# A change to a kernel

A Trainium2 kernel in Tile. Each change is traced through the code before it is run; then its result is given, and at the end why.

## The inputs

From the reference program:

~~~python
D_MODEL = 1024
BATCH = 1
SEQ = 2048
DEPTH = 1
DEC_BATCH = 8
DEC_SEQ = 1
PAST_LEN = 4096
PAGE_SIZE = 128
HEAD_DIM = 64
N_HEADS = D_MODEL // HEAD_DIM
KV_HEADS = N_HEADS // 4
GROUP = N_HEADS // KV_HEADS
Q_W = N_HEADS * HEAD_DIM
KV_W = KV_HEADS * HEAD_DIM
WINDOW = 128
BLK = WINDOW
N_BUCKETS = 32
MAX_EXACT = N_BUCKETS // 2
MAX_DIST = WINDOW
ATT_SCALE = HEAD_DIM ** -0.5
RNN_W = D_MODEL
N_BLOCKS = 16
BLOCK_W = RNN_W // N_BLOCKS
CONV_W = 4
LRU_C = 8.0
EPS = 1e-6
NEG = -1e30
SPLITS = (Q_W, KV_W, KV_W, Q_W, RNN_W, RNN_W, D_MODEL, D_MODEL)
IN_W = sum(SPLITS)
kernel_name = 'hybrid_swa_sink_rglru_gated_merge_step'
_drawn_inputs = setup_inputs
def setup_inputs(seed: int = 0) -> dict:
    key = jax.random.key(seed)
    ks = jax.random.split(key, 28)
    f32 = jnp.float32
    nrm = lambda k, s, sc: jax.random.normal(k, s, f32) * sc
    W = min(WINDOW, PAST_LEN)
    a8 = jax.random.uniform(ks[22], (DEPTH, RNN_W), f32, minval=0.9, maxval=0.999)
    s = a8 ** (1.0 / LRU_C)
    lam = jnp.log(s) - jnp.log1p(-s)
    return {
        'x_prompt': nrm(ks[0], (BATCH, SEQ, D_MODEL), 1.0),
        'x_sample': nrm(ks[1], (DEC_BATCH, DEC_SEQ, D_MODEL), 1.0),
        'cache_k': nrm(ks[2], (DEPTH, DEC_BATCH, W, KV_HEADS, HEAD_DIM), 1.0),
        'cache_v': nrm(ks[3], (DEPTH, DEC_BATCH, W, KV_HEADS, HEAD_DIM), 1.0),
        'state_conv': nrm(ks[4], (DEPTH, DEC_BATCH, CONV_W - 1, RNN_W), 1.0),
        'state_h': nrm(ks[5], (DEPTH, DEC_BATCH, RNN_W), 0.5),
        'c_prompt': nrm(ks[6], (BATCH, D_MODEL), 1.0),
        'c_sample': nrm(ks[7], (DEC_BATCH, D_MODEL), 1.0),
        'rel_table': nrm(ks[8], (N_BUCKETS, N_HEADS), 0.5),
        'norm_g': 1.0 + nrm(ks[9], (DEPTH, D_MODEL), 0.02),
        'w_ada': nrm(ks[10], (DEPTH, D_MODEL, 3 * D_MODEL), 0.5 * D_MODEL ** -0.5),
        'b_ada': nrm(ks[11], (DEPTH, 3 * D_MODEL), 0.01),
        'w_in': nrm(ks[12], (DEPTH, D_MODEL, IN_W), D_MODEL ** -0.5),
        'q_norm_g': 1.0 + nrm(ks[13], (DEPTH, HEAD_DIM), 0.02),
        'k_norm_g': 1.0 + nrm(ks[14], (DEPTH, HEAD_DIM), 0.02),
        'sinks': nrm(ks[15], (DEPTH, N_HEADS), 0.5),
        'w_conv': nrm(ks[16], (DEPTH, CONV_W, RNN_W), CONV_W ** -0.5),
        'b_conv': nrm(ks[17], (DEPTH, RNN_W), 0.01),
        'w_rg_a': nrm(ks[18], (DEPTH, N_BLOCKS, BLOCK_W, BLOCK_W), BLOCK_W ** -0.5),
        'b_rg_a': nrm(ks[19], (DEPTH, RNN_W), 0.01),
        'w_rg_x': nrm(ks[20], (DEPTH, N_BLOCKS, BLOCK_W, BLOCK_W), BLOCK_W ** -0.5),
        'b_rg_x': nrm(ks[21], (DEPTH, RNN_W), 0.01),
        'lru_lambda': lam,
        'w_proj_attn': nrm(ks[23], (DEPTH, Q_W, D_MODEL), Q_W ** -0.5),
        'w_proj_rnn': nrm(ks[24], (DEPTH, RNN_W, D_MODEL), RNN_W ** -0.5),
        'w_out': nrm(ks[25], (DEPTH, D_MODEL, D_MODEL), D_MODEL ** -0.5),
    }
def setup_inputs(seed=0):
    import zlib
    import numpy as np
    out = dict(_drawn_inputs(seed))
    spreads = {}
    factors = {'rel_table': 4.781,
     'norm_g': 3.062,
     'b_ada': 2.823,
     'q_norm_g': 8.0,
     'k_norm_g': 2.911,
     'sinks': 64.0,
     'b_rg_a': 43.23,
     'b_rg_x': 28.704,
     'b_conv': 4.168}
    for name, (base, spread) in spreads.items():
        noise = np.random.default_rng([zlib.crc32(name.encode()), seed]).standard_normal(out[name].shape)
        drawn = base * np.exp(spread * noise) if base else spread * noise
        out[name] = __import__('jax').numpy.asarray(drawn.astype(out[name].dtype))
    for name, factor in factors.items():
        out[name] = (out[name] * factor).astype(out[name].dtype)
    return out
~~~

## The kernel

This version passes the check below. Parts that the changes do not touch are left out, as marked.

~~~python
import heapq
import math
from contextlib import ExitStack
import numpy as np
import concourse.bass as bass
import concourse.tile as tile
from concourse import mybir
from concourse.masks import make_identity
from concourse._compat import with_exitstack
F32 = mybir.dt.float32
F32R = mybir.dt.float32r
I32 = mybir.dt.int32
# ... lines 13 to 33 left out
def tile_hybrid_step(ctx: ExitStack, tc: tile.TileContext, x_prompt, x_sample, cache_k, cache_v, state_conv,
# ... lines 35 to 51 left out
    V, A, G_, T_, ld = (Pinned(e) for e in (nc.vector, nc.scalar, nc.gpsimd, nc.tensor, nc.sync))
# ... lines 53 to 59 left out
    pg = ctx.enter_context(tc.tile_pool(name="pg", bufs=3, space=PSUM))
# ... lines 61 to 63 left out
    def nm(s):
        cnt[0] += 1
        return f"{s}_{cnt[0]}"
    class Ring:
        def __init__(self, pool, tag, n):
            self.pool, self.tag, self.idle, self.held = pool, tag, list(range(n)), {}
        def get(self, shape, dt=F32):
            i = self.idle.pop(0)
# ... lines 72 to 76 left out
    def free(*ts):
        for t in ts:
            r = rings[id(t) in rings[1].held]
            r.idle.append(r.held.pop(id(t))[1])
# ... lines 81 to 85 left out
        return pg.tile([P, 512], F32, tag="g", name=nm("pg"))
# ... lines 87 to 106 left out
            i2 = V.tensor_tensor(lo, src, hi.bitcast(F32), op=ALU.subtract)
            if pin:
                tc.keep_in_program_order(i1)
                tc.keep_in_program_order(i2)
            free(src)
            for k in range(512 // c):
                out.append((hi[:, k * c:(k + 1) * c], lo[:, k * c:(k + 1) * c], (hi, lo)))
        return out
    def drop(ws):
        seen = set()
        for w in ws:
            if id(w[2][0]) not in seen:
                seen.add(id(w[2][0]))
                free(*w[2])
    def raw_u128(w, col):
        return load_raw([[(lambda r: r.rearrange("p (k c) -> p k c", c=128),
                           w[h * 512:h * 512 + 512, col:col + 128].rearrange("(k p) c -> p k c", p=P))]
                         for h in range(2)])
    def load_u128_pair(w, Gp, j):
        return load_raw([[(lambda r, gg=gg: r.rearrange("p (k c) -> p k c", c=128)[:, :, gg * 64:gg * 64 + 64],
                           w[h * 512:h * 512 + 512, gg * 256 + Gp * 512 + j * 64:gg * 256 + Gp * 512 + j * 64 + 64]
                           .rearrange("(k p) c -> p k c", p=P)) for gg in range(2)] for h in range(2)])
    def half_srcs(rows, cols):
        out = []
        for h in range(2):
            srcs, o = [], 0
            for c0, n in cols:
                srcs.append((lambda r, o=o, n=n: r.rearrange("p (k c) -> p k c", c=256)[:, :, o:o + n],
                             rows[h * 256:h * 256 + 256, c0:c0 + n].rearrange("(k p) c -> p k c", p=P)))
                o += n
            out.append(srcs)
        return out
    def load_half(rows, cols, pin=False):
        return split_raw(load_raw(half_srcs(rows, cols)), 256, pin)
    def load_u256(w, cols):
        return load_half(w[0:512, :], cols) + load_half(w[512:1024, :], cols)
    def col(xs, k, c0, n):
        t, o = xs[k][c0 // 512], c0 % 512
        return t[:, 0, o:o + n], t[:, 1, o:o + n]
    def gemm_a(ps, wu, xs, c0):
        for k in range(KT):
            wh, wl, _ = wu[k]
            xh, xl = col(xs, k, c0, P)
            T_.matmul(ps[:, :256], xh, wh, start=(k == 0), stop=False)
            T_.matmul(ps[:, :256], xh, wl, start=False, stop=False)
            T_.matmul(ps[:, :256], xl, wh, start=False, stop=(k == KT - 1))
    def gemm_s1(wu, sa):
        ps = PG()
        for k in range(KT):
            wh, wl, _ = wu[k]
            T_.matmul(ps[0:40, :256], sa[:, k, :], wh, start=(k == 0), stop=False)
            T_.matmul(ps[0:40, :256], sa[:, k, :], wl, start=False, stop=(k == KT - 1))
        return ps
    def gemm_s2(dst, ps):
        t = H([256])
        A.copy(t[0:NS], ps[32:32 + NS, :256])
        V.tensor_tensor(dst, ps[0:NS, :256], t[0:NS], op=ALU.add)
    def gemm_s(dst, wu, sa):
        gemm_s2(dst, gemm_s1(wu, sa))
    ident = C([P, P], tag="ident")
    make_identity(nc, ident)
    onesm = H([P])
    G_.memset(onesm, 1.0)
    maskf = C([P, P], tag="maskf")
    G_.affine_select(maskf, onesm, pattern=[[1, P]], compare_op=ALU.is_gt, fill=0.0, base=0, channel_multiplier=-1)
    mask_prev = maskf.bitcast(I32).unsqueeze(1).broadcast_to([P, 2, P])
    mcT = C([P, P], tag="mcT")
    G_.affine_select(mcT, onesm, pattern=[[1, P]], compare_op=ALU.is_ge, fill=0.0, base=0, channel_multiplier=-1)
    mcT4 = mcT.unsqueeze(1).broadcast_to([P, 4, P])
    bigc = C([P, 1], tag="bigc")
    G_.memset(bigc, NEGV)
    bigp = bigc.unsqueeze(2).broadcast_to([P, 2, P])
    mhalf = C([P, 8], tag="mhalf")
    G_.memset(mhalf, -0.5)
# ... lines 181 to 184 left out
    def rstd_of(dst, ss, n, inv):
        G_.tensor_scalar(dst, ss, inv, EPS, op0=ALU.mult, op1=ALU.add)
        G_.tensor_tensor(dst, dst, mhalf[0:dst.shape[0], 0:n], op=ALU.pow)
# ... lines 188 to 198 left out
    G_.memset(cT, 0.0)
# ... lines 200 to 208 left out
    def vrows_rest():
# ... lines 210 to 218 left out
        yield
# ... lines 220 to 222 left out
        yield
    modT = C([P, 24, 9], tag="modT")
    def mod_load(tiles, rawp, n):
        raws = [rawp([n, 256]) for _ in range(KT // n)]
# ... lines 227 to 235 left out
    def col_tiled(ps, cols, rk, n):
        for half in range(2):
            for g in range(4):
                T_.matmul(ps[32 * g:32 * g + 32, :n], cols[:, half * 4 + g, :], rk[half * 4 + g],
# ... lines 240 to 255 left out
    def samples_gemm(rk, n, xF, dst, psp, psp2):
        mn = col_tiled(psp(), xF, rk, n)
        yield
# ... lines 259 to 264 left out
        yield
# ... lines 266 to 275 left out
    for t in wgr + [hsF, yaF]:
        G_.memset(t, 0.0)
# ... lines 278 to 290 left out
    def rms_rows(xs, n):
        ss, ss2 = M([1]), M([1])
        junk = Tt([512])
        for x, a in zip(xs, (ss, ss2)):
            A.activation(junk[0:n], x[0:n], AF.Square, accum_out=a[0:n])
        free(junk)
        G_.tensor_tensor(ss[0:n], ss[0:n], ss2[0:n], op=ALU.add)
# ... lines 298 to 313 left out
    def h_samples(out):
        xs = [Tt([512]) for _ in range(2)]
        for h in range(2):
            ld.dma_start(xs[h][0:NS], x_sample[:, 0, h * 512:h * 512 + 512])
        yield
        rms_rows(xs, NS)
        yield
# ... lines 321 to 328 left out
        G_.memset(sa.bitcast(F32), 0.0)
        A.copy(sa[:, :, 0:NS], t)
        V.tensor_tensor(sa[:, :, 32:32 + NS], t, sa[:, :, 0:NS].bitcast(F32), op=ALU.subtract)
        yield
    def phase_h(line, t0):
        def group(g, t0):
# ... lines 335 to 349 left out
            for f in range(KT):
                line.on(t0 + 11 + f, SIDE, lambda f=f: turn(f))
        for g in range(2):
            group(g, t0 + 12 * g)
    def head_rstd(ps, n):
        sq = H([256])
        A.activation(sq[0:n], ps[0:n, 0:256], AF.Square)
# ... lines 357 to 362 left out
    def k_tile(s, tt, ps, kT):
# ... lines 364 to 367 left out
        yield
        p2 = PT()
        for Gp in range(2):
            T_.transpose(p2[:, Gp * P:(Gp + 1) * P], kn[:, 2 * Gp:2 * Gp + 2, :].rearrange("p h d -> p (h d)"), ident)
        for Gp in range(2):
            src = p2[:, Gp * P:(Gp + 1) * P]
            hi, lo = (z[:, tt * P:(tt + 1) * P] for z in kT[Gp])
            A.activation(hi, src, AF.Identity, scale=kg)
            V.scalar_tensor_tensor(lo, src, kg, hi.bitcast(F32), op0=ALU.mult, op1=ALU.subtract)
            if s == 0 and tt == 7:
                A.copy(KCh[:, Gp, :], hi)
                A.copy(KCl[:, Gp, :], lo)
# ... lines 380 to 383 left out
        yield
# ... lines 385 to 405 left out
    def kv_tiles():
        kT = [[S([SW], F32R), S([SW], F32R)] for _ in range(2)]
        vt = [S([4, 256]) for _ in range(2)], [Tt([2, 256]) for _ in range(4)]
        return kT, vt
    def phase_kv(s, hT, sa, kT, vt, wk, wv, start, tts, side, attn):
        def half(ps, tt, h):
            for j, w in enumerate((wk, wv)):
                for k in range(4 * h, 4 * h + 4):
                    wh, wl, _ = w[k]
# ... lines 415 to 424 left out
        def flush(n):
            while len(pend) > n:
                next(pend.pop(0))
        next(attn)
        for tt, ps in start:
            evac(ps, tt)
        for tt in tts[:-2]:
# ... lines 432 to 437 left out
            next(side, None)
        if s == 1:
            kv_samples(wk, wv, sa)
        two = [(tt, PG()) for tt in tts[-2:]]
        for tt, ps in two:
            half(ps, tt, 0)
            flush(0)
            next(side, None)
        drop(wk[0:4] + wv[0:4])
        next(attn)
        for tt, ps in two:
            half(ps, tt, 1)
            evac(ps, tt)
        drop(wk[4:8] + wv[4:8])
        for _ in side:
            pass
        return pend
    def phase_attn(s, hT, sa, kT, vt, chunks, line):
        ya, mbs, kcs = {}, {}, {}
        def stage_a1(ps):
            sq = H([256])
            A.activation(sq, ps[:, 0:256], AF.Square)
            ss = M([4])
            V.tensor_reduce(ss, sq.rearrange("p (h d) -> p h d", d=HD), op=ALU.add, axis=AX.X)
            rstd_of(ss, ss, 4, 1.0 / HD)
            return ss
        def stage_a2(ps, ss):
            qn = H([2, 2, HD])
            V.tensor_tensor(qn, ps[:, :256].rearrange("p (gg j d) -> p j gg d", gg=2, j=2),
                            ss.rearrange("p (gg j) -> p j gg", gg=2).unsqueeze(3).broadcast_to([P, 2, 2, HD]),
                            op=ALU.mult)
            return qn
        def stage_b1(u, tt, qn):
            Gp, jj = u // 2, u % 2
            if tt == 0 and s > 0:
                kcs[u] = [H([256], F32R), H([256], F32R)]
                for kc, car, cur in zip(kcs[u], (KCh, KCl), kT[Gp]):
                    A.copy(kc[:, 0:P], car[:, Gp, :])
                    A.copy(kc[:, P:256], cur[:, 0:P])
            p2 = PT()
            for jl in range(2):
                T_.transpose(p2[:, jl * P:(jl + 1) * P], qn[:, jl].rearrange("p g d -> p (g d)"), ident)
            qh, ql = H([2, P], F32R), H([2, P], F32R)
            src = p2[:, :256].rearrange("p (j c) -> p j c", j=2)
            A.activation(qh, src, AF.Identity, scale=qg)
            V.scalar_tensor_tensor(ql, src, qg, qh.bitcast(F32), op0=ALU.mult, op1=ALU.subtract)
            return qh, ql
        def stage_b2(u, tt, qh, ql):
            Gp = u // 2
            first = s == 0 and tt == 0
            lps = [PQ().rearrange("p (j k) -> p j k", j=2) for _ in range(2)]
            if first:
                kh, kl = (z[:, 0:P] for z in kT[Gp])
            elif tt == 0:
                kh, kl = kcs[u]
            else:
                kh, kl = (z[:, (tt - 1) * P:(tt + 1) * P] for z in kT[Gp])
            for n, (a, b) in enumerate(((qh, kh), (qh, kl), (ql, kh))):
                for jl in range(2):
                    for gg in range(2):
                        r = slice(gg * 64, gg * 64 + 64)
                        T_.matmul(lps[gg][:, jl, P if first else 0:256], a[r, jl, :], b[r], start=(n == 0 and jl == 0),
                                  stop=(n == 2), skip_group_check=True)
            return lps
        def stage_b0(u):
            lt = Tt([4, 129])
            G_.tensor_copy(lt[:, :, 128:129], skn[:, u * 4:u * 4 + 4].unsqueeze(2))
            return lt
        def stage_b3(u, tt, lps, lt):
            Gp, jj = u // 2, u % 2
            mb = mbs[Gp]
            first = s == 0 and tt == 0
            nmx = M([4])
            for gg in range(2):
                lp = lps[gg]
                V.copy_predicated(lp[:, :, P:256], mask_prev, bigp if first else lp[:, :, 0:P])
                for jl in range(2):
                    i = 2 * jl + gg
                    hh = gg * 4 + 2 * jj + jl
                    V.tensor_tensor_reduce(lt[:, i, 0:P], lp[:, jl, P:256], mb[:, hh, :], scale=1.0,
                                           scalar=skn[:, u * 4 + i:u * 4 + i + 1], op0=ALU.add, op1=ALU.min,
                                           accum_out=nmx[:, i:i + 1])
            sm = M([4])
            for i in (0, 2, 1, 3):
                A.activation(lt[:, i, :], lt[:, i, :], AF.Exp, bias=nmx[:, i:i + 1], scale=-1.0,
                             accum_out=sm[:, i:i + 1])
            return lt, sm
        def stage_b4(lt, sm):
            V.reciprocal(sm, sm)
            G_.tensor_tensor(lt[:, :, 0:P], lt[:, :, 0:P], sm.unsqueeze(2).broadcast_to([P, 4, P]), op=ALU.mult)
            return lt
        def stage_c1(u, tt, lt):
            p3 = PT().rearrange("p (h q) -> p h q", h=4)
            for i in range(4):
                T_.transpose(p3[:, i, :], lt[:, i, 0:P], ident)
            free(lt)
            pc = Tt([4, P])
            if s == 0 and tt == 0:
                V.tensor_tensor(pc, p3, mcT4, op=ALU.mult)
                return [(vt[0][0][:, 0, :], pc)]
            pa = Tt([4, P])
            A.copy(pa, p3)
            V.tensor_tensor(pc, p3, mcT4, op=ALU.mult)
            return [(v_before(vt, tt), pa), (vt[1][tt // 2][:, tt % 2, :], pc)]
        def stage_c2(u, tt, parts):
            Gp = u // 2
            po = PT()
            for gg in range(2):
                g = 2 * Gp + gg
                for n, (vv, pm) in enumerate(parts):
                    T_.matmul(po[gg * 64:gg * 64 + 64, 0:256], vv[:, g * HD:(g + 1) * HD],
                              pm.rearrange("p (j g) q -> p g j q", g=2)[:, gg], start=(n == 0),
                              stop=(n == len(parts) - 1))
            free(*(pm for _, pm in parts))
            for jl in range(2):
                f = 2 * u + jl
                if f not in ya:
                    ya[f] = S([1024])
                y, o = ya[f][:, tt * P:(tt + 1) * P], po[:, jl * P:(jl + 1) * P]
                if u == 0:
                    V.tensor_tensor(y, o, y, op=ALU.mult)
                else:
                    A.copy(y, o)
        def stage_s(u):
            zs = H([256])
# ... lines 563 to 568 stand in the diff
            V.tensor_tensor(qn[0:NS], zs[0:NS].rearrange("p (gg j d) -> p j gg d", gg=2, j=2),
                            ss[0:NS].rearrange("p (gg j) -> p j gg", gg=2).unsqueeze(3).broadcast_to([NS, 2, 2, HD]),
                            op=ALU.mult)
            yield
            p2 = PT()
            for jl in range(2):
                T_.transpose(p2[:, jl * NS:(jl + 1) * NS], qn[0:NS, jl].rearrange("p g d -> p (g d)"),
                             ident[0:NS, 0:NS])
            V.tensor_scalar(qsT[:, 2 * u:2 * u + 2, :], p2[:, 0:16].rearrange("p (j b) -> p j b", j=2), qg, None,
                            op0=ALU.mult)
            yield
        seq = [(u, tt) for u in range(4) for tt in range(8)]
        N = len(seq)
        nt = 2 * len(chunks)
        GA = (0, 1, KT)
        wga = {}
        def q_raw(u, h):
            Gp, jj = u // 2, u % 2
            return load_raw(half_srcs(w_in[0][h * 512:(h + 1) * 512],
                                      [(OFF_Q + Gp * 512 + gg * 256 + jj * P, P) for gg in range(2)]))
        def ga_raw(f):
            if f == KT:
                return raw_u128(w_in[0], OFF_MA)
            return load_u128_pair(w_in[0][:, OFF_GA:], f // 4, f % 4)
        def ga_half(n):
            f, c, h = GA[n // nt], n % nt // 2, n % 2
            c0, w = chunks[c]
            if h == 0:
                gps[0] = PG()
                if c == 0 and f < KT:
                    ya[f] = S([1024])
            ps = gps[0]
            for k in range(4 * h, 4 * h + 4):
                wh, wl, _ = wga[f][k]
                xh, xl = col(hT, k, c0, w)
                T_.matmul(ps[:, :w], wh, xh, start=(k == 0), stop=False)
                T_.matmul(ps[:, :w], wh, xl, start=False, stop=False)
                T_.matmul(ps[:, :w], wl, xh, start=False, stop=(k == KT - 1))
            if h == 0:
                return None
            def evac_ma():
                t = Tt([512])
                A.activation(t[:, :w], ps[:, :w], AF.Tanh, scale=0.5)
                st.dma_start(tmad[s, f - KT, :, c0:c0 + w], t)
                free(t)
            def evac():
                sg = ya[f]
                t = Tt([512])
                A.activation(t[:, :w], ps[:, :w], AF.Tanh, scale=0.5)
                V.scalar_tensor_tensor(sg[:, c0:c0 + w], t[:, :w], 1.0, ps[:, :w], op0=ALU.add, op1=ALU.mult)
                free(t)
            if c == len(chunks) - 1:
                drop(wga.pop(f))
# ... lines 622 to 628 stand in the diff
                  for h in range(2)]
        order = [o if o[3:5] != ("g", 0) else (-1, 0) + o[2:] for o in order]
        order.sort(key=lambda o: o[:3] + o[5:])
        loads = [o[3:6] for o in order if o[6] == 0]
        raws, wqs = [], {}
        def prefetch(most=2):
            while loads and len(raws) < most:
                kind, n, r = loads.pop(0)
                raws.append(q_raw(n, r) if kind == "q" else ga_raw(n))
        def weights(i, end):
            while order and order[0][:2] <= (i, end):
                _, _, _, kind, n, r, h = order.pop(0)
                dst = (wqs if kind == "q" else wga).setdefault(n, [])
                dst.extend(split_raw(raws[0], 256 if kind == "q" else 128, halves=(h,)))
                if h == 1:
                    if s == 1 and kind == "g":
                        raw = [r_.rearrange("p (k c) -> p k c", c=128) for r_ in raws[0]]
                        gsm.append(samples_gemm([raw[k // 4][:, k % 4, :] for k in range(KT)], P, hsF,
                                                (sgaS if n < KT else maS)[:, n % KT:n % KT + 1, :], PG,
                                                PT))
                        next(gsm[-1])
                    raws.pop(0)
                    prefetch()
        hdone, gsm = 0, []
        smp = [stage_s(u) for u in range(4)]
        pinned[0] = True
        prefetch(3)
        pinned[0] = s == 1
        yield
        pinned[0] = True
        weights(-1, 0)
        pinned[0] = s == 1
        pend = yield
        pinned[0] = True
        weights(-1, 1)
        ps_, qn_, c_, sm_, lt_ = {}, {}, {}, {}, {}
        for i in range(N + 4):
            evacs = []
            gsm_ready = len(gsm)
            if 2 <= i <= N + 1:
                lt_[i - 2] = stage_b4(*sm_.pop(i - 2))
            weights(i, 0)
            if 1 <= i <= N:
                ub, tb = seq[i - 1]
                if tb == 0 and ub % 2 == 0:
                    mbs[ub // 2] = S([8, P])
                    ld.dma_start(mbs[ub // 2], Md[:, ub // 2 * 8:ub // 2 * 8 + 8])
                lt = stage_b0(ub)
            def fill(n):
                nonlocal hdone
                while hdone < n:
                    evacs.append(ga_half(hdone))
                    hdone += 1
            if i == N:
                fill(nh - 1)
            if i > N:
                line.emit(2 * (i - N - 1))
            if i < N:
                u, tt = seq[i]
                ps_[i] = PG()
                gemm_a(ps_[i], wqs[u], hT, tt * P)
                if s == 1 and tt == 2:
                    next(smp[u])
                if tt == 7:
                    drop(wqs.pop(u))
# ... lines 694 to 699 stand in the diff
                next(pend.pop(0))
            if i > N:
                line.emit(2 * (i - N - 1) + 1)
            if i >= 4:
                u4, t4 = seq[i - 4]
                stage_c2(u4, t4, c_.pop(i - 4))
                if u4 == 3 and t4 % 2:
                    free(vt[1][t4 // 2])
                if t4 == 7:
                    for f in (2 * u4, 2 * u4 + 1):
                        st.dma_start(yad[s, f], ya[f])
                        free(ya.pop(f))
            fill(want[i])
            if 1 <= i <= N:
                sm_[i - 1] = stage_b3(ub, tb, stage_b2(ub, tb, *b), lt)
                if ub % 2 and tb == 7:
                    free(mbs.pop(ub // 2), *kT[ub // 2])
            if i < N:
                qn_[i] = stage_a2(ps_.pop(i), ss)
# ... lines 719 to 729 stand in the diff
        for g in gsm:
            next(g)
        if sa is not None:
            free(sa)
        free(*vt[0])
        yield
    def sample_attn():
        def window(cache, i, c):
            bb, Gp = c // 2, c % 2
            t = Tt([4, P])
            ld.dma_start(t[0:127].rearrange("p b (g d) -> p b g d", g=2),
                         cache[0, 4 * bb:4 * bb + 4, 1:128, 2 * Gp:2 * Gp + 2, :].rearrange("b t g d -> t b g d"))
            ld.dma_start(t[127:128], knd[4 * bb:4 * bb + 4, i, Gp * P:(Gp + 1) * P].unsqueeze(0))
            return t
        kw = [window(cache_k, 0, 0)]
        bs = H([2, P])
        G_.memset(bs, 0.0)
        sks = M([2])
        G_.memset(sks, 0.0)
        for b4 in range(4):
            r = slice(b4 * 32, b4 * 32 + 8)
            ld.dma_start(bs[r], Ed[:, 0:P].rearrange("(G r) w -> r G w", G=2))
            ld.dma_start(sks[r], sinks[0].rearrange("(G r) -> r G", G=2))
        yield
        yield
        yield
        lp = PT().rearrange("p (c k) -> p c k", c=4)
        for c in range(4):
            bb, Gp = c // 2, c % 2
            if c < 3:
                kw.append(window(cache_k, 0, c + 1))
            ps = PT()
            for b in range(4):
                T_.transpose(ps[:, b * P:(b + 1) * P], kw[c][:, b, :], ident)
            free(kw[c])
            kt = Tt([4, P])
            V.tensor_copy(kt, ps.rearrange("p (b k) -> p b k", b=4))
            qd = H([4, 32])
            G_.memset(qd, 0.0)
            for gg in range(2):
                r = slice(gg * 64, gg * 64 + 64)
                V.tensor_copy(qd[r, :, gg * 4:gg * 4 + 4],
                              qsT[r, Gp * 4:Gp * 4 + 4, 4 * bb:4 * bb + 4].rearrange("p j b -> p b j"))
            yield
            for b in range(4):
                T_.matmul(lp[32 * b:32 * b + 32, c, :], qd[:, b, :], kt[:, b, :], start=True, stop=True)
            free(kt)
            yield
        G_.tensor_scalar(sks, sks, -1.0, None, op0=ALU.mult)
        lt = Tt([4, 129])
        nmx, sm = M([4]), M([4])
        for c in range(4):
            V.tensor_copy(lt[:, c, 128:129], sks[:, c % 2:c % 2 + 1])
            V.tensor_tensor_reduce(lt[:, c, 0:P], lp[:, c, :], bs[:, c % 2, :], scale=1.0,
                                   scalar=sks[:, c % 2:c % 2 + 1], op0=ALU.add, op1=ALU.min,
# ... lines 785 to 790 stand in the diff
        yield
        yield
        ps = PT()
        for c in range(4):
            T_.transpose(ps[:, c * P:(c + 1) * P], lt[:, c, 0:P], ident)
        free(lt)
        pT = Tt([4, P])
        V.tensor_copy(pT, ps.rearrange("p (c r) -> p c r", c=4))
        yield
        po = PT()
        for c in range(4):
            if c < 3:
                vw.append(window(cache_v, 1, c + 1))
            for b in range(4):
                T_.matmul(po[32 * b:32 * b + 32, c * P:(c + 1) * P], pT[:, c, 32 * b:32 * b + 32], vw[c][:, b, :],
                          start=True, stop=True)
            free(vw[c])
            yield
        free(pT)
        on = Tt([4, P])
        V.tensor_copy(on, po.rearrange("p (c r) -> p c r", c=4))
        yield
        ps = PT()
        for c in range(4):
            T_.transpose(ps[:, c * P:(c + 1) * P], on[:, c, :], ident)
        free(on)
        t = H([KT, NS])
        A.activation(t, sgaS, AF.Tanh, scale=0.5)
        V.scalar_tensor_tensor(sgaS, t, 1.0, sgaS, op0=ALU.add, op1=ALU.mult)
        pv = ps.rearrange("p (bb G b r) -> p bb G b r", bb=2, G=2, b=4)
        for gg in range(2):
            r = slice(gg * 64, gg * 64 + 64)
            for bb in range(2):
                for Gp in range(2):
                    V.tensor_tensor(yaF[r, Gp * 4:Gp * 4 + 4, bb * 4:bb * 4 + 4],
                                    pv[r, bb, Gp, :, gg * 4:gg * 4 + 4].rearrange("p b j -> p j b"),
                                    sgaS[r, Gp * 4:Gp * 4 + 4, bb * 4:bb * 4 + 4], op=ALU.mult)
        yield
    EVAC, SIDE, SPLIT, FORM, CHAIN, LATE, STORE, LOAD = range(8)
    class Line:
# ... lines 831 to 852 left out
        def steps(self, gen, ts, rank):
            for t in ts:
                self.on(t, rank, lambda: next(gen, None))
    def samples_at(line, t, q, n, xF, dst, done=None):
# ... lines 857 to 865 left out
        def copy():
            mn = H([256])
            A.copy(mn[:, :n], box.pop()[:, :n])
            box.append(mn)
        def back():
            mn = box.pop()
# ... lines 872 to 875 left out
        def reduce():
            ps = box.pop()
# ... lines 878 to 880 left out
        line.on(t, SIDE, partial)
        line.on(t + 1, EVAC, copy)
        line.on(t + 2, SIDE, back)
# ... lines 884 to 889 left out
    class Fast:
        def __init__(self, line, F, src, evac, samples=None, base=None, late=False):
# ... lines 892 to 902 left out
        def mm(self, n):
# ... lines 904 to 913 left out
            free(*self.W.pop(wn))
            if self.final:
                free(*self.F[xn])
        def place(self, s):
# ... lines 918 to 957 left out
            def add(i, j, bn):
                x, t = part.pop((i, j))
# ... lines 960 to 975 left out
    class Plain:
        ORDER = ((0, 0), (0, 1), (1, 0), (1, 1))
        def __init__(self, line, x, load, evac, samples=None, order=ORDER):
            self.line, self.x, self.load, self.evac, self.samples, self.order = line, x, load, evac, samples, order
            self.q, self.W, self.bank, self.gone, self.early = {}, {}, {}, {}, 0
        def mm(self, n):
            h, c = self.order[n]
# ... lines 983 to 991 left out
            if h not in [o[0] for o in self.order[n + 1:]]:
                free(*self.W.pop(h))
            if (h, c) in self.gone:
                free(*(self.x[4 * h + k][c] for k in range(4)))
        def place(self, s):
# ... lines 997 to 1004 left out
            for h in range(2):
                n = min(n for n in range(4) if self.order[n][0] == h)
# ... lines 1007 to 1011 left out
            for n, (h, c) in enumerate(self.order):
                if h == 1:
                    line.on(s[n] + 1, EVAC, lambda c=c: self.evac(c, self.bank.pop(c)))
    def stages(s, hT, hT1=None, side=None):
        line = Line()
        seq = []
# ... lines 1018 to 1026 left out
        def forms_of_h(k, t0):
# ... lines 1028 to 1041 left out
            def first():
                split("T2", "T2")
                sub(G_, "x22", "x12", "x12")
                sub(G_, "x21", "T2", "x21")
# ... lines 1046 to 1117 left out
        seq += [(m1, 0), (m1, 1), (mr0, 0), (m1, 2), (m1, 3), (ga1, 0), (mr0, 1), (ga1, 1)]
        for n in range(2, 7):
            seq += [(mr0, n), (ga1, n)]
        for k in range(4):
            forms_of_h(k, (0, 2, 4, 6)[k])
        def pair(a, b):
            t0 = len(seq)
            for n in range(7):
                seq.extend([(a, n), (b, n)])
            return t0
        def rnn(p):
# ... lines 1129 to 1168 left out
            def chain(i, j, c):
                f = fs[i]
                v = gt[i, j] = {}
                def conv():
                    x = xr[i, j]
                    t = v["x"] = Tt([512])
                    A.activation(t, x[:, 0:512], AF.Identity, scale=VT[:, 32 + f:33 + f], bias=VT[:, 64 + f:65 + f])
                    for k in range(1, 4):
                        V.scalar_tensor_tensor(t, x[:, k:k + 512], VT[:, 32 + 8 * k + f:33 + 8 * k + f], t,
                                               op0=ALU.mult, op1=ALU.add)
                    free(x)
                def split():
                    v["h"], v["l"] = Tt([512], F32R), Tt([512], F32R)
                    split_to(v["h"], v["l"], v["x"])
                def gates():
                    wgh, wgl = wg[i]
                    for g in range(2):
                        ps = v[g] = PT()
                        T_.matmul(ps, wgh[:, g, :], v["h"], start=True, stop=False)
                        T_.matmul(ps, wgh[:, g, :], v["l"], start=False, stop=False)
                        T_.matmul(ps, wgl[:, g, :], v["h"], start=False, stop=True)
                    free(v["h"], v["l"])
                def tanhs():
                    for g, n in enumerate("ri"):
                        v[n] = Tt([512])
                        A.activation(v[n], v[g], AF.Tanh, scale=0.5, bias=ba2[:, 8 * g + f:8 * g + f + 1])
                def exps():
                    v["a"] = Tt([512])
                    A.activation(v["a"], v["r"], AF.Exp, scale=c4[:, 8 + f:9 + f], bias=c4[:, 8 + f:9 + f])
                    A.activation(v["r"], v["r"], AF.Tanh, scale=c4[:, f:f + 1], bias=c4[:, f:f + 1])
                    V.scalar_tensor_tensor(v["i"], v["i"], 1.0, v["x"], op0=ALU.add, op1=ALU.mult)
# ... lines 1200 to 1206 stand in the diff
                    A.activation(v["r"], v["r"], AF.Sqrt, scale=0.25)
                def drive():
                    G_.tensor_tensor(v["i"], v["i"], v["r"], op=ALU.mult)
                    free(v["r"])
                def scan():
                    V.tensor_tensor_scan(v["s"], v["a"], v["i"], HC[:, f:f + 1], op0=ALU.mult, op1=ALU.add)
                    V.tensor_copy(HC[:, f:f + 1], v["s"][:, 511:512])
                    free(v["a"], v["i"])
                def load():
                    v["g"] = Tt([512])
                    ld.dma_start(v["g"], chunk(sgd, f, j))
                def out():
                    G_.tensor_tensor(v["s"], v["s"], v["g"], op=ALU.mult)
                    free(v["g"])
                def store():
                    st.dma_start(chunk(yrd, f, j), v["s"])
                    free(v["s"])
                end = max(c[i, 0], c[i, 1]) + 9 + j
                c = c[i, j]
                for t, rank, fn in ((0, CHAIN, conv), (1, CHAIN, split), (3, SIDE, gates), (4, CHAIN, tanhs),
                                    (5, CHAIN, exps), (6, CHAIN, square), (7, CHAIN, under)):
                    line.on(c + t, rank, fn)
                line.on(end - 1 - j, CHAIN, sqrt)
                for t, rank, fn in ((0, CHAIN, drive), (1, CHAIN, scan), (-2, LOAD, load), (2, CHAIN, out),
                                    (3, STORE, store)):
                    line.on(end + t, rank, fn)
                return end + 3
            def bc(c):
                return VT[:, c + fs[0]:c + fs[0] + 2].unsqueeze(2).broadcast_to([P, 2, NS])
            def samples_conv():
# ... lines 1237 to 1251 left out
            def samples_state():
                x, ps = smp["xc"], smp["ps"]
                tr, ti, a, hS = (M([2, NS]) for _ in range(4))
# ... lines 1255 to 1287 left out
            if s == 1:
                g = c[1, 0] + 3
                line.on(g, SIDE, samples_gates)
# ... lines 1291 to 1300 left out
        seq[-1][0].final = True
        rnn_end = len(seq)
# ... lines 1303 to 1313 left out
        def xtiles():
            return [[None, None] for _ in range(KT)]
# ... lines 1316 to 1325 left out
        def pa(f):
# ... lines 1327 to 1339 left out
            t0 = len(seq)
            seq.extend((u, n) for n in range(4))
# ... lines 1342 to 1346 left out
        u.gone = set(u.order)
        pa_end = len(seq)
        for i, (k, c) in enumerate(quarters):
            load_split(yrd, yrx, k, c, pa_end - 8 + i // 2 if i < 8 else pa_end - 3 + (i - 8) // 2, 3)
        def pr(f):
# ... lines 1352 to 1362 left out
            def store(c):
                t1 = ts.pop(c)[0]
# ... lines 1365 to 1372 left out
            t0 = len(seq)
            if f < KT - 2:
                seq.extend((u, n) for n in range(4))
# ... lines 1376 to 1380 left out
        u.gone = set(u.order)
        for n in range(4):
            seq.extend([(last_pr, n), (u, n)])
        pr_end = len(seq)
        O = {n: [None] * 4 for _, n, _ in PROD}
# ... lines 1386 to 1390 left out
        def forms_of_out(k, t0):
# ... lines 1392 to 1396 left out
            def scale():
                for n in ("x11", "x12", "x22", "x21"):
                    G_.tensor_tensor(x[n], x[n], gate[int(n[2]) - 1], op=ALU.mult)
# ... lines 1400 to 1406 left out
            def first():
                split("x11", "x11")
                sub(V, "x12", "x11", "x11")
                sub(G_, "x22", "x12", "x12")
            def second():
# ... lines 1412 to 1414 left out
                sub(G_, "x21", "T2", "x21")
# ... lines 1416 to 1425 left out
        def out(u):
# ... lines 1427 to 1441 left out
            return Fast(line, O, src, evac, base=lambda i, j: x.pop((i, j)), late=u < 2), load
# ... lines 1443 to 1449 left out
        o_end = len(seq)
# ... lines 1451 to 1456 left out
                    q[k] = Tt([2, 256])
                    ld.dma_start(q[k], w_out[0][k * 256:(k + 1) * 256, u * 256:u * 256 + 256]
                                 .rearrange("(k p) c -> p k c", p=P))
            line.on(t0 - 4, LOAD, load)
            samples_at(line, t0, lambda k, i: q[k // 2][:, k % 2, i * P:(i + 1) * P], 256, mgF, z,
                       lambda: V.tensor_tensor(o, z, g[:, :, 0:NS], op=ALU.mult))
            line.on(t0, LATE, lambda: free(*q.values()))
        if s == 1:
            for u in range(4):
                samples_out(u)
        where = {}
        for t, (u, n) in enumerate(seq):
            line.mm.append(lambda u=u, n=n: u.mm(n))
            where.setdefault(u, []).append(t)
        for u, ts in where.items():
            u.place(ts)
        if s == 0:
            line.steps(gate_side(), range(10, 40), SIDE)
            phase_h(line, rnn_end + 4)
            for k in range(KT):
                hT1.append([None, None])
            for i, (k, c) in enumerate([(k, c) for c in range(2) for k in range(KT)]):
                reload_h(line, hT1, k, c, o_end - 12 + 3 * i // 4)
            line.steps(h_samples(side), range(o_end - 13, o_end - 1, 2), SIDE)
            side["k"], side["v"] = [], []
            for i, (h, n, off) in enumerate(((0, "k", OFF_K), (0, "v", OFF_V), (1, "k", OFF_K), (1, "v", OFF_V))):
                box = []
                line.on(o_end - 14 + 2 * i, LOAD, lambda h=h, off=off, box=box: box.append(
                    load_raw(half_srcs(w_in[0][h * 512:(h + 1) * 512], [(off, 256)]))))
                for q in range(2):
# ... lines 1487 to 1493 stand in the diff
    def reload_h(line, hT, k, c, t):
        box = []
        def load():
            box.append(Tt([512]))
            ld.dma_start(box[0], hd[1, k, :, c * 512:(c + 1) * 512])
        def split():
            hT[k][c] = S([2, 512], F32R)
            split_to(hT[k][c][:, 0, :], hT[k][c][:, 1, :], box[0])
            free(box[0])
        line.on(t - 3, LOAD, load)
        line.on(t, FORM, split)
    def gate_side():
        sel8 = H([P])
        V.tensor_copy(sel8, sel1.broadcast_to([P, P]))
        for t in range(16, 24, 2):
            raws = mod_load([t, t + 1], Tt, 2)
            br = H([256])
            ld.dma_start(br[0:1], b_ada[:, t * P:t * P + 256])
            yield
            yield
            yield
            mn = col_tiled(PT(), cT, raws[0], 256)
            free(*raws[1])
            yield
            mod_finish([t, t + 1], mn, PT)
            V.tensor_scalar(modT[:, t:t + 2, :], modT[:, t:t + 2, :], 0.25, None, op0=ALU.mult)
            yield
            ps = PT()
            T_.matmul(ps[:, :256], sel8, mn, start=True, stop=False)
            T_.matmul(ps[:, :256], q1, br[0:1], start=False, stop=True)
# ... lines 1524 to 1526 left out
            yield
    def samples_y():
# ... lines 1529 to 1531 left out
        yield
# ... lines 1533 to 1537 left out
        yield
    def state_out():
# ... lines 1540 to 1551 left out
        yield
# ... lines 1553 to 1556 left out
    def x_load(n):
        for _ in range(n):
# ... lines 1559 to 1564 left out
    def kv_load():
        w = w_in[0][len(wkv) * 512:(len(wkv) + 1) * 512]
        wkv.append([load_half(w, [(OFF_K, 256)], True), load_half(w, [(OFF_V, 256)], True)])
# ... lines 1568 to 1576 left out
    def bias_table():
# ... lines 1578 to 1581 left out
        yield
# ... lines 1583 to 1588 left out
        yield
    mrevs = []
    def bias_load():
        for Gp in range(2):
            mrev = S([8, P])
            src = bass.AP(tensor=Ed.tensor, offset=Ed.offset + Gp * 8 * 256, ap=[[1, P], [256, 8], [1, P]])
# ... lines 1595 to 1597 left out
    G_.memset(flip, 0.0)
    G_.affine_select(flip, flip, pattern=[[1, P]], compare_op=ALU.not_equal, fill=1.0, base=-127, channel_multiplier=1)
    def bias_expand():
        for Gp in range(2):
            mfl = S([8, P])
            for i in range(2):
                yield
                ps = PT()
                T_.matmul(ps, flip, mrevs[Gp][:, 4 * i:4 * i + 4, :].rearrange("p a b -> p (a b)"), start=True, stop=True)
                V.tensor_copy(mfl[:, 4 * i:4 * i + 4, :], ps.rearrange("p (a b) -> p a b", b=P))
            st.dma_start(Md[:, Gp * 8:Gp * 8 + 8], mfl)
            free(mfl, mrevs[Gp])
# ... lines 1610 to 1623 left out
    tc.keep_in_program_order(G_.memset(oh, 1.0))
    tc.keep_in_program_order(G_.affine_select(oh[:, 0:16], oh[:, 0:16], pattern=[[-1, 16]], compare_op=ALU.is_equal,
                                              fill=0.0, base=127, channel_multiplier=-1))
    for b in range(16, 32):
        ds_ = [d for d in range(P) if bucket_of(d) == b]
        for base, cm in ((127 - min(ds_), -1), (max(ds_) - 127, 1)):
            tc.keep_in_program_order(G_.affine_select(oh[:, b:b + 1], oh[:, b:b + 1], pattern=[[0, 1]],
# ... lines 1631 to 1634 left out
    for f in range(KT):
# ... lines 1636 to 1651 left out
        hT.append([S([2, 512], F32R) for _ in range(2)])
        x_evac(0, f)
        xh, xl = col(hT, f, 0, 512)
        for tt in range(4):
            c = slice(tt * P, (tt + 1) * P)
            for j in range(2):
                wh, wl, _ = wkv[f // 4][j][f % 4]
# ... lines 1659 to 1684 left out
    e8, s8, q8, r8 = (M([8]) for _ in range(4))
    A.activation(e8, lam, AF.Abs)
    A.activation(e8, e8, AF.Exp, scale=-1.0)
# ... lines 1688 to 1710 left out
    for dst, src in ((k_win_s[0, :, 0:127], cache_k[0, :, 1:128]), (v_win_s[0, :, 0:127], cache_v[0, :, 1:128]),
                     (conv_s[0, :, 0:2], state_conv[0, :, 1:3])):
        tc.keep_in_program_order(G_.dma_start(dst, src))
    hT1, side = [], {}
    line = stages(0, hT, hT1, side)
# ... lines 1716 to 1719 left out
    line = stages(1, hT1)
# ... lines 1721 to 1732 left out
def kernel(**inputs):
# ... lines 1734 to 1738 left out
    for name in _INS:
        a = np.ascontiguousarray(inputs[name])
        arrays[f"in_{name}_dram"] = a
        args.append(nc.dram_tensor(f"in_{name}_dram", a.shape, mybir.dt.from_np(a.dtype), kind="ExternalInput").ap())
    for i, (shape, dtype) in enumerate(_OUTS):
        args.append(nc.dram_tensor(f"out_{i}_dram", shape, mybir.dt.from_np(np.dtype(dtype)), kind="ExternalOutput").ap())
# ... lines 1745 to 1748 left out
~~~

## The check

Each version is built for the chip and then run in the instruction-level simulator with its race detector on. The run must end, and the outputs must be finite and agree with the reference within bounds. A version can fail by a data race, a semaphore race, a deadlock, NaN or inf, wrong values, a read of memory that it has not written, or a refusal by the build. The simulator fills memory that was never written with NaN and refuses most reads of bytes that still belong to an earlier tile. Tile gives a tile its slot at its first write; tiles of one tag take their slots in the order in which the code first writes them, while other ready work may be reordered; a deadlock over slots is found when the kernel is built.

## Change 1, to the kernel above

~~~diff
--- before.py
+++ after.py
@@ -563,6 +563,7 @@
             ps = gemm_s1(wqs[u], sa)
             yield
             gemm_s2(zs[0:NS], ps)
+            yield
             ss = head_rstd(zs, NS)
             yield
             qn = H([2, 2, HD])
@@ -622,7 +623,7 @@
             return evac if f < KT else evac_ma
         gps = [None]
         nh = len(GA) * nt
-        want = [4, 6, 6] + [2 * nt] * (N - 4) + [nh - 2] + [nh] * 4
+        want = [3, 5, 7] + [2 * nt] * (N - 4) + [nh - 2] + [nh] * 4
         order = [(next(i for i in range(N) if want[i] > n * nt) if n > 1 else max(n - 1, 0), 0, 2, "g", f, 0, h)
                  for n, f in enumerate(GA) for h in range(2)]
         order += [(8 * u - 5 + 2 * r + h if u else -1, int(u > 0), 1, "q", u, r, h) for u in range(4) for r in range(2)
@@ -694,6 +695,8 @@
                 ss = stage_a1(ps_[i])
             if 1 <= i <= N:
                 b = stage_b1(ub, tb, qn_.pop(i - 1))
+            if i:
+                weights(i - 1, 1)
             if 3 <= i < N + 3:
                 c_[i - 3] = stage_c1(*seq[i - 3], lt_.pop(i - 3))
             if i < N and pend:
@@ -719,11 +722,10 @@
             for e in evacs:
                 if e:
                     e()
-            if s == 1 and i < N and tt in (2, 3, 4):
+            if s == 1 and i < N and tt in (2, 4, 6, 7):
                 next(smp[u])
             if gsm and gsm_ready:
                 next(gsm.pop(0))
-            weights(i, 1)
             if N - 7 <= i <= N:
                 for t in range(2):
                     line.emit(2 * (i - N - 1) + t)
@@ -785,6 +787,7 @@
                                    accum_out=nmx[:, c:c + 1])
         for c in range(4):
             A.activation(lt[:, c, :], lt[:, c, :], AF.Exp, bias=nmx[:, c:c + 1], scale=-1.0, accum_out=sm[:, c:c + 1])
+        yield
         V.reciprocal(sm, sm)
         V.tensor_tensor(lt[:, :, 0:P], lt[:, :, 0:P], sm.unsqueeze(2).broadcast_to([P, 4, P]), op=ALU.mult)
         vw = [window(cache_v, 1, 0)]
@@ -1200,7 +1203,7 @@
                     free(v["x"])
                 def square():
                     v["s"] = Tt([512])
-                    G_.tensor_tensor(v["s"], v["a"], v["a"], op=ALU.mult)
+                    A.activation(v["s"], v["a"], AF.Square)
                 def under():
                     V.scalar_tensor_tensor(v["r"], v["s"], 1.0, v["r"], op0=ALU.add, op1=ALU.mult)
                 def sqrt():
@@ -1487,7 +1490,7 @@
                     line.on(o_end - 8 + 2 * i + q, SPLIT, lambda n=n, q=q, box=box: side[n].extend(
                         split_raw(box[0], 256, halves=(q,))))
         else:
-            line.steps(sample_attn(), range(8, 30), SIDE)
+            line.steps(sample_attn(), range(7, 30), SIDE)
             line.steps(state_out(), [end + 1], SIDE)
             line.steps(samples_y(), [o_end - 6, o_end - 5], SIDE)
         return line
~~~

### Trace

1. Hunks in order.
 - `stage_s`: one more `yield` between `gemm_s2` and `head_rstd`. It touches `zs` and `ss`.
 - `want`: the first entries go from 4, 6, 6 to 3, 5, 7. This moves the `ga_half` calls and their `PG()` banks (tag "g", `bufs=3`).
 - `weights(i, 1)` moves from the end of trip i to the middle of trip i+1, as `weights(i - 1, 1)`.
 - `next(smp[u])` at the trip end moves from tt 2, 3, 4 to 2, 4, 6, 7.
 - `sample_attn`: one more `yield` before `V.reciprocal`.
 - `square`: GpSimd multiply becomes an ACT `Square`.
 - `sample_attn` starts at step 7 instead of 8.

2. `stage_s` counts. The yields now follow gemm_s1, gemm_s2, head_rstd, the `qn` multiply and the transposes, which is five. The calls are one at `tt == 2` inside the gemm part plus four at the trip end (2, 4, 6, 7), also five. `wqs[u]` is read only at the first call, at tt 2, before `drop(wqs.pop(u))` at tt 7. The counts agree, and `gemm_s2` still runs at the end of the tt = 2 trip.

3. `zs` is written at the end of tt 2 and last read at the end of tt 6, with about four `H` tiles made in each trip between. The size of the `H` pool is in a left-out line, so nothing is concluded from it.

4. `weights` move. Does the split of the next q block come too late? For u = 1 the keys are (3,1), (4,1), (5,1), (6,1). At the top of trip i, `weights(i, 0)` pops every key `<= (i, 0)`, and (i-1, 1) is below (i, 0). So the new mid-trip call finds nothing left. The (6,1) entry is split at the top of trip 7, and `gemm_a(ps_[i], wqs[u], ...)` first uses u = 1 at trip 8. The last key, (22,1), goes at trip 23, and u = 3 starts at 24. It closes on the tuple comparison.

5. `order` for the GA weights. SEQ = 2048 over two values of s gives 1024 columns in chunks of 512 (`col` uses `c0 // 512`, `ya` is `S([1024])`), so nt = 4 and nh = 12. `want` is [3, 5, 7], then 8 for trips 3 to 30, 10 at trip 31 and 12 for the last four, length 36 = N + 4. The first i with want > 8 is still 31. GA 0 is split at (-1,0) and GA 1 at the top of trip 0, before any half that reads them.

6. Halves by trip.
 - Trip 0: n = 0, 1, 2.
 - Trip 1: n = 3, 4.
 - Trip 2: n = 5, 6.
 - Trip 3: n = 7.
 
 Formerly they were 0–3, then 4–5, then none, then 6–7. Now an accumulation group stays open across a trip edge, since h = 0 takes `gps[0] = PG()` and h = 1 closes it later. `ya[0]` and `ya[1]` are complete by the end of trip 3, before `stage_c2` at i = 4 reads them, so the values are in time.

7. PG slots, trips 0 and 1. Trip 0 takes ps_[0], f0c0 and f0c1, three tiles. At its end `stage_a2` releases ps_[0] and the evac releases f0c0, while f0c1 stays open. Trip 1 takes ps_[1], finishes f0c1 with n = 3 and opens f1c0 with n = 4. That is three live at once, and it fits.

8. PG slots, trip 2, s = 0. f1c0 (open), ps_[2] and f1c1 (n = 6) are three tiles. It fits exactly.

9. PG slots, trip 2, s = 1. Here tt = 2, so `if s == 1 and tt == 2: next(smp[u])` runs `gemm_s1`, which has its own `ps = PG()`. In code order the trip holds f1c0 (open since trip 1), ps_[2] and the samples bank. `fill(7)` then does n = 5 on f1c0 and n = 6 on a fourth `PG()`. The first write of that fourth tile is the first matmul of n = 6, and it must wait until one of three holders is released.

10. Who releases them?
 - ps_[2]: last read by `stage_a2(ps_.pop(i), ss)`, on VectorE, printed after `stage_b3(...)`.
 - f1c0: read by its evac, in `for e in evacs`, later still; `evacs` is filled by n = 5 and run only at the trip end.
 - samples bank: read by `gemm_s2` (`A.copy`, then `V.tensor_tensor`), called from `next(smp[u])` after the evacs.
 
 All three follow `stage_b3` of trip 2 in code. That stage opens with `V.copy_predicated(lp...)`, which needs the logits of `stage_b2`. Those are `T_.matmul` calls written after `fill(want[i])`, so they lie behind n = 6 on TensorE.

11. Could the queue order be relaxed so that `stage_b2` goes ahead of n = 6? `T_`, `V` and `A` are `Pinned` wrappers, and `pinned[0] = True` is set just before this loop. Elsewhere in the printed code pinning means `tc.keep_in_program_order`. The body of `Pinned` is left out. With pinning, the Trainium skill's PSUM page agrees for the hardware: VectorE and ScalarE queues are strict FIFO and matmuls start in program order.

12. The cycle is then closed. n = 6 waits for a "g" slot. On VectorE, `stage_a2` and the add of `gemm_s2` are behind `stage_b3`. On ScalarE, the Tanh of the f1c0 evac and the copy of `gemm_s2` are behind `stage_b3`'s Exp, which needs `nmx` from VectorE. `stage_b3` needs `stage_b2`, and that is queued on TensorE behind n = 6. Formerly `want[2] = 6` left no half in trip 2, and f1c0 had been finished and evacuated in trip 1, so only ps_[2] and the samples bank were live.

13. Later tt = 2 trips (10, 18, 26): `want` is 8 throughout, so no GA bank is open. Trip 3 has ps_[3] and f1c1 only. Just the one trip is affected.

14. `sample_attn`: 21 yields against `range(7, 30)`, 23 calls, so the generator runs to its end. The stages from `reciprocal` on keep their old steps. `kw` reads `knd` one step earlier, through tracked DRAM.

15. `square`: `v["s"]` is a fresh `Tt([512])`, and `v["a"]` is written by the Exp on the same engine in `exps`, one step earlier. SBUF to SBUF on ACT is legal, and `under` reads `v["s"]` a step later. The values do not change.

16. `Tt` ring: `wga[0]` is now dropped in trip 1 instead of trip 0, so slightly more is held at the end of trip 0. The ring length is in a left-out line, so no total can be formed.

17. Weighing. The four "g" tiles against three slots in trip 2 of the s = 1 pass follow from printed lines on the pinned order. The ring and `H` questions are only possible. The forecast is a slot deadlock found when the kernel is built.

Verdict before the run: it deadlocks (chance of passing: 7 in 100).

### Result

The version deadlocked.

~~~text
DeadlockException: Deadlock detected!
Tile pg_2266_11524 (needed by I-11525, InstMatmult from kernel.py::47) is waiting for a slot of tag 'g' of pool 'pg' (bufs=3); all of that tag's slots are held by pg_2248_11404, pg_2258_11456, pg_2260_11482.
If the tiles on a line above must be live at the same time, raise bufs= for their tag or give some of them another tag.
  line 1748, in kernel: with _tile.TileContext(nc) as tc:
~~~

## Trying a fix

Steps 9, 10 and 12 found this fault. The message's pg_2266_11524 fits the n = 6 bank, and pg_2248_11404, pg_2258_11456 and pg_2260_11482 fit f1c0, ps_[2] and the samples bank, filling tag 'g' (bufs=3). A repair must keep n = 6 out of trip 2 when s = 1.

~~~diff
--- before.py
+++ after.py
@@ -624,5 +624,5 @@
         gps = [None]
         nh = len(GA) * nt
-        want = [3, 5, 7] + [2 * nt] * (N - 4) + [nh - 2] + [nh] * 4
+        want = [3, 5, 7 - s] + [2 * nt] * (N - 4) + [nh - 2] + [nh] * 4
         order = [(next(i for i in range(N) if want[i] > n * nt) if n > 1 else max(n - 1, 0), 0, 2, "g", f, 0, h)
                  for n, f in enumerate(GA) for h in range(2)]
~~~

With s = 1 trip 2 now only closes f1c0, so three banks are live; n = 6 follows in trip 3, after the evac, stage_a2 and gemm_s2 have released theirs. The entry above 8 is still trip 31, so the weight order stands. The remaining risk is zs, which lives from tt 2 to tt 6 across roughly sixteen later H tiles; that pool's depth is in a left-out line, so a second slot deadlock may appear. Chance of passing: 60 in 100.

The patched version passed the check.

The pass confirms that keeping half 6 out of trip 2 for s = 1 ends the slot deadlock; the patched version was not run on a chip. The patch cures the fault: the matmul is reordered, not hidden from the check. It gives up the earlier half 6 in that pass and keeps 7 for s = 0. Moving the samples call off trip 2 would be another place, not run, so "must keep n = 6 out of trip 2" says too much: the need is only that no fourth bank is asked for before one of the three can be released. The `zs` doubt rests on a left-out depth, and this order passed.

## Why change 1 failed

A matmul that waits for a slot must not stand, in a pinned order, ahead of the work that frees one. The limit comes from `bufs=3` on tag 'g', the order from the code. Before the change, `want[1]` = `want[2]` = 6 protected these lines: half 5 closed its bank in trip 1 and no half ran in trip 2.

On a chip. The build stops while the instructions are being ordered, so no program exists and nothing reaches a chip.

The trace in hindsight. The right cause. Step 9 decided it and steps 10 to 12 closed the cycle; the deadlock bears them out, and so does the pass with half 6 moved. Recounts agree: 36 entries in `want`, five `stage_s` yields and calls, 21 yields against 23 calls in `sample_attn`.

Step 7 leaves out the `PG` that `samples_gemm` takes in `weights(0, 0)` for s == 1; its release is in left-out lines. Step 11 rests on the unprinted `Pinned`, step 5 on unprinted `chunks`, and step 16 guesses that the weights sit in the `Tt` ring. Step 15's "The values do not change" says too much: the Trainium skill's page "ScalarE: Activation LUTs" gives square a budget of 1 ULP, and the passing run shows only that the outputs stay within the bounds.

The patched version keeps the moved `weights`, the new yields and the ACT `Square`, so step 3's `zs` doubt is settled for the check. It also keeps step 16's later drop of `wga[0]`, since `want[0]` is still 3; that doubt is settled for the check too. No second fault showed.

To carry over. When a change lets a tile stay live across a trip edge, as the schedule table does here for a PSUM accumulation, count the live tiles of its tag against `bufs` in each trip, on the branch with extra users such as s == 1 at `tt == 2`. Where they exceed `bufs`, check whether, in an order that is kept, every release stands behind the write that waits for the slot, directly or through the work that it needs.
